# A change to a kernel

A Trainium2 kernel in raw Bass. Each change is traced through the code before it is run; then its result is given, and at the end why.

## The inputs

From the reference program:

~~~python
D_MODEL = 2048
BATCH = 1
SEQ = 256
DEPTH = 2
N_A_LAYERS = DEPTH // 2
N_B_LAYERS = DEPTH - N_A_LAYERS
EXPAND = 2
D_INNER = EXPAND * D_MODEL
HG_KEY_DIM = 128
HG_HEADS = D_MODEL // HG_KEY_DIM
HG_KEY_TOTAL = HG_HEADS * HG_KEY_DIM
HG_VAL_DIM = D_INNER // HG_HEADS
HG_CHUNK = 64
MLA_HEADS = 32
Q_LORA = 768
KV_LORA = 512
NOPE_DIM = 128
ROPE_DIM = 64
V_DIM = 128
ATTN_BLOCK = 128
ROPE_THETA = 10000.0
EPS = 1e-6
kernel_name = "yoco_hgrn2_mla_hybrid"
_drawn_inputs = setup_inputs
def setup_inputs(seed: int = 0) -> dict:
    key = jax.random.key(seed)
    ks = jax.random.split(key, 20)
    def w(k, shape, fan_in):
        return jax.random.normal(k, shape, jnp.float32) * fan_in ** -0.5
    def gain(k, shape):
        return 1.0 + 0.02 * jax.random.normal(k, shape, jnp.float32)
    hg_in_cols = 2 * HG_KEY_TOTAL + 2 * D_INNER
    return {
        "x": jax.random.normal(ks[0], (BATCH, SEQ, D_MODEL), jnp.float32),
        "norm_g": gain(ks[1], (DEPTH, D_MODEL)),
        "hg_w_in": w(ks[2], (N_A_LAYERS, D_MODEL, hg_in_cols), D_MODEL),
        "hg_g_norm": gain(ks[3], (N_A_LAYERS, HG_VAL_DIM)),
        "hg_w_out": w(ks[4], (N_A_LAYERS, D_INNER, D_MODEL), D_INNER),
        "hg_lb": 0.5 * jax.random.normal(ks[5], (DEPTH, HG_KEY_TOTAL), jnp.float32),
        "kv_in_norm_g": gain(ks[6], (D_MODEL,)),
        "w_kv_down": w(ks[7], (D_MODEL, KV_LORA + ROPE_DIM), D_MODEL),
        "kv_norm_g": gain(ks[8], (KV_LORA,)),
        "w_kv_up": w(ks[9], (KV_LORA, MLA_HEADS * (NOPE_DIM + V_DIM)), KV_LORA),
        "mla_w_in": w(ks[10], (N_B_LAYERS, D_MODEL, Q_LORA + D_INNER), D_MODEL),
        "mla_q_norm_g": gain(ks[11], (N_B_LAYERS, Q_LORA)),
        "mla_w_q_up": w(ks[12], (N_B_LAYERS, Q_LORA, MLA_HEADS * (NOPE_DIM + ROPE_DIM)), Q_LORA),
        "mla_w_out": w(ks[13], (N_B_LAYERS, D_INNER, D_MODEL), D_INNER),
        "final_norm_g": gain(ks[14], (D_MODEL,)),
    }
def setup_inputs(seed=0):
    import zlib
    import numpy as np
    out = dict(_drawn_inputs(seed))
    spreads = {}
    factors = {'hg_g_norm': 5.983,
     'kv_in_norm_g': 8.0,
     'kv_norm_g': 8.0,
     'mla_q_norm_g': 8.0,
     'final_norm_g': 2.785}
    for name, (base, spread) in spreads.items():
        noise = np.random.default_rng([zlib.crc32(name.encode()), seed]).standard_normal(out[name].shape)
        drawn = base * np.exp(spread * noise) if base else spread * noise
        out[name] = __import__('jax').numpy.asarray(drawn.astype(out[name].dtype))
    for name, factor in factors.items():
        out[name] = (out[name] * factor).astype(out[name].dtype)
    return out
~~~

## The kernel

This version passes the check below. Parts that the changes do not touch are left out, as marked.

~~~python
import concourse.bass as bass
from concourse import mybir
from contextlib import ExitStack
TOKENS = 256
TILES = TOKENS // 128
D_MODEL = 2048
D_INNER = 4096
KEY_DIM = 128
HG_HEADS = 16
HG_VAL = 256
MLA_HEADS = 32
Q_LORA = 768
KV_LORA = 512
NOPE = 128
ROPE = 64
V_DIM = 128
EPS = 1e-6
ATT_SCALE = float(NOPE + ROPE) ** -0.5
MASKED = -1e30
SMALLEST_F = 1e-19
KT = D_MODEL // 128
KT_INNER = D_INNER // 128
KT_Q = Q_LORA // 128
KT_C = KV_LORA // 128
UNIT = 1024
UNIT_Q = 1152
RING = 4
AHEAD = 3
STEPS = 8
A_UNITS = 24
B_UNITS = 16
GROUPS = D_MODEL // 512
O_UNITS = KT_INNER // 2
KV_UNITS = 8
CQ_UNITS = 12
ROPE_UNITS = 2
C_UNITS = KV_UNITS + CQ_UNITS + ROPE_UNITS
# ... lines 38 to 42 left out
UNITS = OUT0 + GROUPS * O_UNITS
LEVELS = 8
LEVELS_AT = 9
SCORES_AT = (18, 19)
OUT_AT = 22
CONST_COLS = 128 + 128 + 256 + 256 + 384
LEVEL_COLS = (LEVELS - 1) * 128
MASK_COLS = LEVEL_COLS + 2 * 128
PAIR = 2 * TOKENS
GAIN_COLS = 3 * KT + KT_C + KT_Q + 2 + 2 * HG_HEADS
def build(nc, w_a, w_o, w_c, w_bkv, w_bq, w_bg, w_out, x, consts, masks, gains, final_g, out, h_store):
    fp32 = mybir.dt.float32
    f32r = mybir.dt.float32r
    ALU = mybir.AluOpType
    ACT = mybir.ActivationFunctionType
    AX = mybir.AxisListType
    ds = bass.ds
    ctx = ExitStack()
    with ctx:
        def sb(name, shape, dt=fp32, stack=ctx):
            return stack.enter_context(nc.sbuf_tensor(name, shape, dt))
        def sem(name):
            return ctx.enter_context(nc.semaphore(name))
# ... lines 66 to 90 left out
        r_x = sb("r_x", [128, TILES])
# ... lines 92 to 98 left out
        a_mem = ExitStack()
        h = sb("h", [128, TILES, D_MODEL], stack=a_mem)
        h_flat = h[:, :, :].rearrange("p t n -> p (t n)")
        qk_dec = h_flat.rearrange("p (l e r t) -> p l e r t", l=LEVELS, e=2, r=2)
        mask_sb = sb("mask_sb", [128, MASK_COLS], stack=a_mem)
        lb_tmp = sb("lb_tmp", [128, 3, HG_HEADS], stack=a_mem)
        lb = sb("lb", [128, HG_HEADS], stack=a_mem)
        one_lb = sb("one_lb", [128, HG_HEADS], stack=a_mem)
        kq = sb("kq", [128, 2 * PAIR], stack=a_mem)
        ranges = sb("ranges", [128, 2 * PAIR], stack=a_mem)
        level_scores = sb("level_scores", [128, LEVEL_COLS], stack=a_mem)
        both_tiles = sb("both_tiles", [128, 2, 128], stack=a_mem)
        att = sb("att", [128, 2, TILES, 128], stack=a_mem)
        cross_own = sb("cross_own", [128, 2 * 128 + 2 * TILES], stack=a_mem)
        cross = cross_own[:, 0:256].rearrange("p (e t) -> p e t", e=2)
        own = cross_own[:, 256:256 + 2 * TILES]
        val = sb("val", [128, TILES, 512], stack=a_mem)
        gate = sb("gate", [128, TILES, 512], stack=a_mem)
        a_mem.close()
        b_mem = ExitStack()
        cT_hi = sb("cT_hi", [128, KT_C, TOKENS], f32r, stack=b_mem)
        cT_lo = sb("cT_lo", [128, KT_C, TOKENS], f32r, stack=b_mem)
        cqT_hi = sb("cqT_hi", [128, KT_Q, TOKENS], f32r, stack=b_mem)
        cqT_lo = sb("cqT_lo", [128, KT_Q, TOKENS], f32r, stack=b_mem)
        k_nope = sb("k_nope", [128, 4, TOKENS], stack=b_mem)
        q_nope = sb("q_nope", [128, 4, TOKENS], stack=b_mem)
# ... lines 125 to 139 left out
        f_mem = ExitStack()
        h_fin = sb("h_fin", [128, TILES, D_MODEL], stack=f_mem)
        final_sb = sb("final_sb", [128, D_MODEL], stack=f_mem)
        f_mem.close()
        ps = ctx.enter_context(nc.psum_tensor("ps", [128, 8 * 512], fp32))
        def bank(b, n=1):
            return ps[:, b * 512:(b + n) * 512]
        raw_ready = [sem(f"raw_ready{i}") for i in range(RING)]
        x_ready = [sem(f"x_ready{g}") for g in range(GROUPS)]
        ident_ready = sem("ident_ready")
        gain_ready = sem("gain_ready")
        const_ready = sem("const_ready")
        x_again = [sem(f"x_again{g}") for g in range(GROUPS)]
        h_stored = sem("h_stored")
        h_back = [sem(f"h_back{g}") for g in range(GROUPS)]
        gain_back = sem("gain_back")
        out_stored = sem("out_stored")
        hi_ready = sem("hi_ready")
        lo_ready = sem("lo_ready")
# ... lines 159 to 183 left out
        own_ready = sem("own_ready")
        cross_done = sem("cross_done")
        masked_ready = sem("masked_ready")
        summed = sem("summed")
        parted = sem("parted")
        cross_ready = sem("cross_ready")
        score_done = sem("score_done")
        att_ready = sem("att_ready")
        val_ready = sem("val_ready")
        o_done = sem("o_done")
        o_sq = sem("o_sq")
        o_ms = sem("o_ms")
        o_norm = sem("o_norm")
        gsig_ready = sem("gsig_ready")
        silu_ready = sem("silu_ready")
        y_ready = sem("y_ready")
        yturn_done = sem("yturn_done")
        y_hi = sem("y_hi")
        y_lo = sem("y_lo")
# ... lines 203 to 243 left out
        def slot(base, n):
            return (base + n) % RING
        def known(v):
            return isinstance(v, int)
        def lo_part(dve, dst, src, gain, high):
            return dve.scalar_tensor_tensor(out=dst, in0=src, scalar=gain, in1=high.bitcast(fp32),
                                            op0=ALU.mult, op1=ALU.subtract)
        def b_cols(n):
            return UNIT_Q if 4 <= n % B_UNITS < 8 else UNIT
        def half(ap, level, i):
            return ap.rearrange("p e (b i m) -> p e b i m", i=2, m=1 << level)[:, :, :, i, :]
        def q_side(mem, head=slice(0, 2)):
            return mem[:, :].rearrange("p (c e r n) -> p r e c n", c=2, e=2, r=2)[:, 1, head]
        def tile_side(mem, tile, side):
            return mem[:, :].rearrange("p (c e r n) -> p c r e n", c=2, e=2, r=2)[:, tile if side else 1 - tile, side]
        def tokens_half(tile, side, level):
            return half(tile_side(ranges, tile, side), level, side ^ tile)
        def last_token(ap, tile):
            m = ap.shape[-1]
            return ap[:, :, :, 0:1] if tile else ap[:, :, :, m - 1:m]
        def places(level, mem):
            dst = qk_dec[:, level].rearrange("p e r n -> p (e r) n")
            src = mem[:, :].rearrange("p (c x n) -> p c x n", c=2, n=128)
            if level == LEVELS - 1:
                return [(dst, src[:, 1])]
            return [(half(dst, level, 1 - c), half(src[:, c], level, 1 - c)) for c in range(2)]
# ... lines 270 to 283 left out
            width = UNIT // rows
            return [(gain[:, kt + e:kt + e + 1], slice(e * width, (e + 1) * width)) for e in range(rows)]
        def unit_number(base, i, per, n):
            return base + i * per + n if known(i) else base + n
        def x_bank(pair):
            return 2 + pair % 6
        @block.sync
        def _(sp):
            x_rows = x.rearrange("(t p) n -> p t n", p=128)
            def load_x(g, done):
                sp.dma_start(h[:, :, g * 512:(g + 1) * 512], x_rows[:, :, g * 512:(g + 1) * 512]).then_inc(done, 16)
            def load(unit, s, src, cols):
                if not known(unit) or unit >= RING:
                    sp.wait_ge(lo_ready, unit - (RING - 1))
                sp.dma_start(w_raw[:, s, 0:cols], src).then_inc(raw_ready[s], 16)
            sp.dma_start(ident, consts[:, 0:128]).then_inc(ident_ready, 16)
            load(0, 0, w_a[0], UNIT)
            load_x(0, x_ready[0])
            sp.dma_start(gain_sb[:, :], gains).then_inc(gain_ready, 16)
            for n in range(1, GROUPS):
                load_x(n, x_ready[n])
                load(n, n, w_a[n], UNIT)
            for n in range(RING, 2 * RING):
                load(n, n - RING, w_a[n], UNIT)
            sp.dma_start(const_sb[:, 128:], consts[:, 128:]).then_inc(const_ready, 16)
            sp.dma_start(mask_sb[:, :], masks).then_inc(const_ready, 16)
            with sp.Fori(2, STEPS * A_UNITS // RING) as i:
                for n in range(RING):
                    load(i * RING + n, n, w_a[i * RING + n], UNIT)
            for n in range(RING):
                load(WO0 + n, slot(WO0, n), w_o[n], UNIT)
            sp.wait_ge(cross_done, STEPS)
            def store_stream(g):
                sp.wait_ge(h_ready, TILES * (g + 1))
                cols = slice(g * 512, (g + 1) * 512)
                sp.dma_start(h_store.rearrange("(t p) n -> p t n", p=128)[:, :, cols], h[:, :, cols]).then_inc(h_stored, 16)
            for i in range(1, GROUPS * O_UNITS // RING):
                if i >= 6 and (i - 6) % 4 == 0:
# ... lines 322 to 334 left out
            for n in range(2 * RING):
                load(OUT0 + n, slot(OUT0, n), w_out[n], UNIT)
            sp.wait_ge(yb_lo, STEPS)
            sp.wait_ge(h_stored, 16 * GROUPS)
            for i in range(2, GROUPS * O_UNITS // RING):
                if i < 2 + GROUPS:
                    cols = slice((i - 2) * 512, (i - 1) * 512)
                    sp.dma_start(h_fin[:, :, cols], h_store.rearrange("(t p) n -> p t n", p=128)[:, :, cols]).then_inc(h_back[i - 2], 16)
                if i == 2 + GROUPS:
                    sp.dma_start(final_sb[:, :], final_g.partition_broadcast(128)).then_inc(gain_back, 16)
                for n in range(RING):
                    load(OUT0 + i * RING + n, slot(OUT0, n), w_out[i * RING + n], UNIT)
            for part in range(TILES * GROUPS):
                tile, g = divmod(part, GROUPS)
                cols = slice(g * 512, (g + 1) * 512)
                sp.wait_ge(fin_scaled, part + 1)
                sp.dma_start(out[0, tile * 128:(tile + 1) * 128, cols], h_fin[:, tile, cols]).then_inc(out_stored, 16)
            sp.wait_ge(out_stored, TILES * GROUPS * 16)
        @block.gpsimd
        def _(pool):
            pool.memset(minus_half[:, :], -0.5).then_inc(half_ready, 1)
            pool.wait_ge(half_ready, 1)
            def rsqrt(dst, n, done):
                pool.tensor_tensor(dst[:, 0:n], ms[:, 0:n], minus_half[:, 0:n], ALU.pow).then_inc(done, 1)
            pool.wait_ge(mean_done, 1)
            rsqrt(r_x, TILES, norm_ready)
            def a_step(j):
                k_sides = ranges[:, :].rearrange("p (x r n) -> p r x n", r=2, n=128)[:, 0]
                pool.memset(k_sides, 0.0).then_inc(behind_clear, 1)
                pool.wait_ge(behind_clear, j + 1)
                for level in range(LEVELS - 1):
                    pool.wait_ge(decay_ready, j * LEVELS + (level + 1))
                    m = 1 << level
                    shape = [128, 2, 64 // m, m]
                    for tile in range(TILES):
                        to_end, to_token = tokens_half(tile, 0, level), tokens_half(tile, 1, level)
                        last = pool.tensor_tensor(to_end, to_end, last_token(to_token, tile).to_broadcast(shape), ALU.add)
                    last.then_inc(behind_added, 1)
                    pool.wait_ge(behind_added, j * (LEVELS - 1) + (level + 1))
                    for tile in range(TILES):
                        to_token = tokens_half(tile, 1, level)
                        earlier = half(tile_side(ranges, tile, 1), level, tile)
                        last = pool.tensor_tensor(to_token, to_token, last_token(earlier, tile).to_broadcast(shape), ALU.add)
                    last.then_inc(range_ready, 1)
                    if level < LEVELS - 2:
                        pool.wait_ge(range_ready, j * (LEVELS - 1) + (level + 1))
                pool.wait_ge(o_ms, j + 1)
                rsqrt(rnorm, 4, o_norm)
            with pool.Fori(0, STEPS) as j:
                a_step(j)
            pool.wait_ge(mean_done, 2)
            rsqrt(r_h, TILES, norm_ready)
            pool.wait_ge(c_ms, 2)
            pool.wait_ge(y_ready, STEPS)
            rsqrt(rnorm, TILES, c_norm)
            pool.wait_ge(c_ms, 4)
            pool.wait_ge(c_scaled, TILES)
            rsqrt(rnorm, TILES, c_norm)
            pool.wait_ge(mean_done, 3)
            rsqrt(rnorm, TILES, fin_norm)
        @block.scalar
        def _(act):
            def split_hi(base, i, per, n, cols=UNIT):
                s = slot(base, n)
                turn = (base + n - s) // RING + 1
                act.wait_ge(raw_ready[s], i * (per // RING * 16) + 16 * turn)
                if not known(i) or base + i * per + n >= RING:
                    act.wait_ge(unit_done, i * per + (base + n - RING + 1))
                for gain, at in unit_gains(unit_number(base, i, per, n)) or [(1.0, slice(0, cols))]:
                    last = act.activation(w_hi[:, s, at], w_raw[:, s, at], ACT.Copy, scale=gain)
                last.then_inc(hi_ready, 1)
            def mean(n, src, width, done):
                act.activation(ms[:, 0:n], src, ACT.Copy, scale=1.0 / width, bias=EPS).then_inc(done, 1)
            def c_mean(src, square, done):
                for t in range(TILES):
                    act.activation(ms[:, t:t + 1], src[:, t:t + 1], ACT.Copy, scale=r_h2[:, square, t:t + 1],
                                   bias=EPS).then_inc(done, 1)
            def x_hi(pair):
                act.wait_ge(turned, pair + 1)
                for e in range(2):
                    kt = 2 * pair + e
                    act.activation(nT_hi[:, kt, :], bank(x_bank(pair))[:, e * TOKENS:(e + 1) * TOKENS], ACT.Copy,
                                   scale=g_hg[:, kt:kt + 1]).then_inc(n_hi, 1)
            def x_squares(g):
                act.wait_ge(x_ready[g], 16)
                for t in range(TILES):
                    if g:
                        act.wait_ge(sq_done, TILES * g + t - 1)
                    act.activation((kq, level_scores)[t][:, 0:512], h[:, t, g * 512:(g + 1) * 512], ACT.Square,
                                   accum_out=sums[:, 8 + 4 * t + g:9 + 4 * t + g]).then_inc(sq_done, 1)
            split_hi(A0, 0, A_UNITS, 0)
            act.wait_ge(gain_ready, 16)
            x_hi(0)
            x_hi(1)
            for n in range(1, AHEAD):
                split_hi(A0, 0, A_UNITS, n)
            def y_out(jp):
                def gate_sigmoid():
                    act.wait_ge(unit_done, jp * A_UNITS + A_UNITS)
                    for t in range(TILES):
                        last = act.activation(gate[:, t, :], bank(4 + t), ACT.Sigmoid, scale=r_x[:, t:t + 1])
                    last.then_inc(gsig_ready, 1)
                def turned_hi():
                    act.wait_ge(yturn_done, jp + 1)
                    for c in range(4):
                        last = act.activation(aT_hi[:, ds(jp * 4 + c, 1), :], ps[:, 4 * 512 + c * 256:4 * 512 + (c + 1) * 256],
                                              ACT.Copy, scale=g_o[:, c % 2:c % 2 + 1])
                    last.then_inc(y_hi, 1)
                return gate_sigmoid, turned_hi
            def a_step(j, first):
                if not first:
                    gate_sigmoid, turned_hi = y_out(j - 1)
                for n in range(A_UNITS):
                    split_hi(A0, j, A_UNITS, n + AHEAD)
                    if first and n + 2 < KT // 2:
                        x_hi(n + 2)
                    if first and n == 3:
                        act.wait_ge(lb_step, 3)
                        act.activation(lb_tmp[:, 0:2, :], lb_tmp[:, 0:2, :], ACT.Exp).then_inc(lb_exp, 1)
                    if first and 2 <= n < 2 + GROUPS:
                        x_squares(n - 2)
                    if first and n == 6:
                        act.wait_ge(h_sum, 1)
                        mean(TILES, h_sums[:, :], D_MODEL, mean_done)
                    if n == 0 and not first:
                        gate_sigmoid()
                    if n == 2 and not first:
                        turned_hi()
                    if n == 7:
                        act.wait_ge(f_ready, j + 1)
                        for tile in range(TILES):
                            last = act.activation(tile_side(kq, tile, 0), tile_side(ranges, tile, 1), ACT.Sigmoid, scale=-1.0)
                        last.then_inc(sig_ready, 1)
                        act.wait_ge(sig_ready, j * 2 + 1)
                        act.activation(q_side(ranges), q_side(ranges), ACT.Sigmoid).then_inc(sig_ready, 1)
                    if n == 8:
                        act.wait_ge(sig_clamped, j + 1)
                        if first:
                            act.wait_ge(lb_step, 7)
                        for e in range(2):
                            head = q_side(ranges, e)
                            act.activation(head, head, ACT.Ln, scale=one_lb[:, ds(j * 2 + e, 1)],
                                           bias=lb[:, ds(j * 2 + e, 1)]).then_inc(logf_ready, 1)
                    if LEVELS_AT <= n < LEVELS_AT + LEVELS:
                        level = n - LEVELS_AT
                        if level == 0:
                            act.wait_ge(logf_ready, j * 2 + 2)
                            act.wait_ge(behind_clear, j + 1)
                        else:
                            act.wait_ge(range_ready, j * (LEVELS - 1) + level)
                        for into, tokens in places(level, ranges):
                            last = act.activation(into, tokens, ACT.Exp)
                        last.then_inc(decay_ready, 1)
                    if n == 17:
                        act.wait_ge(unit_done, j * A_UNITS + 16)
                        for t in range(TILES):
                            last = act.activation(val[:, t, :], bank(2 + t), ACT.Copy, scale=r_x[:, t:t + 1])
                        last.then_inc(val_ready, 1)
                    if n == OUT_AT:
                        act.wait_ge(o_done, j + 1)
                        act.wait_ge(att_ready, j + 1)
                        for i in range(4):
                            last = act.activation(ps[:, i * 256:(i + 1) * 256], ps[:, 6 * 512 + i * 256:6 * 512 + (i + 1) * 256],
                                                  ACT.Square, accum_out=sums[:, i:i + 1])
                        last.then_inc(o_sq, 1)
                        act.wait_ge(o_sq, j + 1)
                        mean(4, sums[:, 0:4], HG_VAL, o_ms)
            a_step(0, True)
            with act.Fori(1, STEPS) as j:
                a_step(j, False)
            def h_squares(g, stream, done):
                for t in range(TILES):
                    act.wait_ge(h_ready, TILES * (done - 1) + t + 1)
                    act.activation(bank(6 + t), stream[:, t, g * 512:(g + 1) * 512], ACT.Square,
                                   accum_out=sums[:, 8 + 4 * t + g:9 + 4 * t + g]).then_inc(h_sq, 1)
            def turned_stream_hi(g):
                act.wait_ge(stream_turned, g + 1)
                act.activation(nT_hi[:, 4 * g:4 * g + 4, :].rearrange("p c t -> p (c t)"), bank(4, 2),
                               ACT.Copy).then_inc(stream_hi, 1)
            gate_sigmoid, turned_hi = y_out(STEPS - 1)
            for g in range(GROUPS):
# ... lines 516 to 525 left out
            for n in range(C_UNITS):
# ... lines 527 to 542 left out
                if n == 11:
                    act.wait_ge(c_turned, 1)
                    act.wait_ge(h_stored, 16 * GROUPS)
                    for kt in range(KT_C):
                        act.activation(cT_hi[:, kt, :], ps[:, kt * TOKENS:(kt + 1) * TOKENS], ACT.Copy,
                                       scale=g_c[:, kt:kt + 1]).then_inc(c_hi, 1)
                if n == KV_UNITS + CQ_UNITS - 1:
                    act.wait_ge(unit_done, KV0 + KV_UNITS + CQ_UNITS)
# ... lines 551 to 557 left out
            def yb_out(jp):
                def gate_sigmoid():
                    act.wait_ge(unit_done, jp * B_UNITS + (B0 + B_UNITS))
                    for t in range(TILES):
                        last = act.activation(gate_b[:, t, :], bank(2 + t), ACT.Sigmoid, scale=r_h[:, t:t + 1])
                    last.then_inc(gbsig_ready, 1)
                def turned_hi():
                    act.wait_ge(ybturn_done, jp + 1)
                    act.activation(aT_hi[:, ds(jp * 4, 4), :].rearrange("p c t -> p (c t)"), bank(6, 2), ACT.Copy).then_inc(yb_hi, 1)
                return gate_sigmoid, turned_hi
            def b_step(j, first):
# ... lines 569 to 619 left out
        def _(dve):
            def split_lo(base, i, per, n, cols=UNIT):
                s = slot(base, n)
                dve.wait_ge(hi_ready, i * per + (base + n + 1))
                gains = unit_gains(unit_number(base, i, per, n))
                if gains is None:
                    last = dve.tensor_tensor(w_lo[:, s, 0:cols], w_raw[:, s, 0:cols], w_hi[:, s, 0:cols].bitcast(fp32),
                                             ALU.subtract)
                for gain, at in gains or []:
                    last = lo_part(dve, w_lo[:, s, at], w_raw[:, s, at], gain, w_hi[:, s, at])
                last.then_inc(lo_ready, 1)
            def x_lo(pair):
                dve.wait_ge(n_hi, 2 * pair + 2)
                for e in range(2):
                    kt = 2 * pair + e
                    lo_part(dve, nT_lo[:, kt, :], bank(x_bank(pair))[:, e * TOKENS:(e + 1) * TOKENS], g_hg[:, kt:kt + 1],
                            nT_hi[:, kt, :]).then_inc(n_lo, 1)
            def layer_logits():
                dve.tensor_tensor(lb_tmp[:, 2, :], lb_in[:, 0:HG_HEADS], lb_in[:, HG_HEADS:], ALU.max).then_inc(lb_step, 1)
                dve.wait_ge(lb_step, 1)
                for layer in range(2):
                    dve.tensor_tensor(lb_tmp[:, layer, :], lb_in[:, layer * HG_HEADS:(layer + 1) * HG_HEADS],
                                      lb_tmp[:, 2, :], ALU.subtract).then_inc(lb_step, 1)
            def lower_bounds():
                dve.wait_ge(lb_exp, 1)
                dve.tensor_tensor(lb_tmp[:, 2, :], lb_tmp[:, 0, :], lb_tmp[:, 1, :], ALU.add).then_inc(lb_step, 1)
                dve.wait_ge(lb_step, 4)
                dve.reciprocal(lb_tmp[:, 2, :], lb_tmp[:, 2, :]).then_inc(lb_step, 1)
                dve.wait_ge(lb_step, 5)
                dve.tensor_tensor(lb[:, :], lb_tmp[:, 0, :], lb_tmp[:, 2, :], ALU.mult).then_inc(lb_step, 1)
                dve.wait_ge(lb_step, 6)
                dve.tensor_scalar(one_lb[:, :], lb[:, :], -1.0, 1.0, ALU.mult, ALU.add).then_inc(lb_step, 1)
            def factor_diagonal(r, norm):
                dve.wait_ge(norm_ready, norm)
                for t in range(TILES):
                    last = dve.tensor_scalar(diag[:, t * 128:(t + 1) * 128], ident, r[:, t:t + 1], None, ALU.mult)
                last.then_inc(diag_ready, 1)
            def take_factor(b, norm):
                dve.wait_ge(factor_done, norm)
                dve.tensor_copy(row_factor[:, :], bank(b)[:, 0:TOKENS]).then_inc(factor_ready, 1)
                dve.wait_ge(factor_ready, norm)
            def by_factor(dst, src, heads):
                return dve.tensor_tensor(dst.rearrange("p (i t) -> p i t", i=heads), src.rearrange("p (i t) -> p i t", i=heads),
                                         row_factor[:, None, :].to_broadcast([128, heads, TOKENS]), ALU.mult)
            def stream_sum(squares_done, squares, done):
                dve.wait_ge(squares_done, squares)
                dve.tensor_reduce(h_sums[:, :], sums[:, 8:16].rearrange("p (t g) -> p t g", t=TILES), AX.X,
                                  ALU.add).then_inc(h_sum, 1)
# ... lines 668 to 674 left out
            def y_out(jp):
                def gated():
                    dve.wait_ge(gsig_ready, jp + 1)
                    for t in range(TILES):
                        last = dve.scalar_tensor_tensor(out=gate[:, t, :], in0=bank(4 + t), scalar=r_x[:, t:t + 1],
                                                        in1=gate[:, t, :], op0=ALU.mult, op1=ALU.mult)
                    last.then_inc(silu_ready, 1)
                    dve.wait_ge(silu_ready, jp + 1)
                    dve.wait_ge(o_norm, jp + 1)
                    for t in range(TILES):
                        for e in range(2):
                            cols = gate[:, t, e * HG_VAL:(e + 1) * HG_VAL]
                            i = 2 * t + e
                            last = dve.scalar_tensor_tensor(
                                out=cols, in0=ps[:, 6 * 512 + i * HG_VAL:6 * 512 + (i + 1) * HG_VAL],
                                scalar=rnorm[:, i:i + 1], in1=cols, op0=ALU.mult, op1=ALU.mult)
                    last.then_inc(y_ready, 1)
                def turned_lo():
                    dve.wait_ge(y_hi, jp + 1)
                    for c in range(4):
                        last = lo_part(dve, aT_lo[:, ds(jp * 4 + c, 1), :], ps[:, 4 * 512 + c * 256:4 * 512 + (c + 1) * 256],
                                       g_o[:, c % 2:c % 2 + 1], aT_hi[:, ds(jp * 4 + c, 1), :])
                    last.then_inc(y_lo, 1)
                return gated, turned_lo
            def a_step(j, first):
                def decayed(level):
                    dve.wait_ge(decay_ready, j * LEVELS + (level + 1))
                    if level == 0:
                        dve.wait_ge(k_ready, j + 1)
                    for into, tokens in places(level, kq):
                        last = dve.tensor_tensor(into, into, tokens, ALU.mult)
                    last.then_inc(qk_ready, 1)
                def take_scores(head):
                    base = (6, 0)[head] * 512
                    dve.wait_ge(score_done, j * 2 + (head + 1))
                    if head or not first:
                        dve.wait_ge(summed, j * 2 + head)
                    dve.tensor_tensor(level_scores[:, :], ps[:, base:base + LEVEL_COLS], mask_sb[:, 0:LEVEL_COLS],
                                      ALU.mult).then_inc(masked_ready, 1)
                    dve.wait_ge(masked_ready, j * 2 + (head + 1))
                    dve.tensor_reduce(both_tiles[:, head, :], level_scores[:, :].rearrange("p (l t) -> p t l", l=LEVELS - 1),
                                      AX.X, ALU.add).then_inc(summed, 1)
                    dve.wait_ge(summed, j * 2 + (head + 1))
                    dve.tensor_tensor(att[:, head, :, :], both_tiles[:, head, None, :].to_broadcast([128, TILES, 128]),
                                      mask_sb[:, LEVEL_COLS:].rearrange("p (t n) -> p t n", t=TILES),
                                      ALU.mult).then_inc(parted, 1)
                def add_own():
                    dve.wait_ge(cross_done, j + 1)
                    dve.tensor_copy(cross_own[:, :], bank(2)[:, 0:256 + 2 * TILES]).then_inc(cross_ready, 1)
                    dve.wait_ge(cross_ready, j + 1)
                    dve.wait_ge(parted, j * 2 + 2)
                    for head in range(2):
                        for tile in range(TILES):
                            i = TILES * head + tile
                            scores = att[:, head, tile, :]
                            last = dve.scalar_tensor_tensor(out=scores, in0=ident, scalar=own[:, i:i + 1], in1=scores,
                                                            op0=ALU.mult, op1=ALU.add)
                    last.then_inc(att_ready, 1)
                if not first:
                    gated, turned_lo = y_out(j - 1)
                for n in range(A_UNITS):
                    split_lo(A0, j, A_UNITS, n + AHEAD)
                    if first and n + 2 < KT // 2:
                        x_lo(n + 2)
                    if first and n == 2:
                        layer_logits()
                    if first and n == 4:
# ... lines 742 to 750 left out
                    if n == 7:
# ... lines 752 to 754 left out
                        for mem, b, done in ((ranges, 1, f_ready), (kq, 0, q_ready)):
                            dve.tensor_tensor(q_side(mem), bank(b).rearrange("p (e t n) -> p e t n", e=2, t=TILES),
                                              row_factor[:, :].rearrange("p (t n) -> p t n", t=TILES)[:, None]
                                              .to_broadcast([128, 2, TILES, 128]), ALU.mult).then_inc(done, 1)
                    if n == 8:
                        dve.wait_ge(sig_ready, j * 2 + 2)
# ... lines 761 to 768 left out
                        decayed(n - LEVELS_AT)
                    if n == LEVELS_AT + LEVELS:
                        dve.wait_ge(qk_ready, j * LEVELS + LEVELS)
                        for tile in range(TILES):
                            k_mem = tile_side(kq, tile, 0)
                            last = dve.tensor_tensor(k_mem, k_mem, tile_side(kq, tile, 1), ALU.mult)
                        last.then_inc(own_ready, 1)
                    if n in SCORES_AT:
                        take_scores(SCORES_AT.index(n))
                    if n == SCORES_AT[1]:
                        add_own()
            a_step(0, True)
            with dve.Fori(1, STEPS) as j:
                a_step(j, False)
            def residual(g, stream, loaded, banks, done):
                dve.wait_ge(loaded, 16)
                dve.wait_ge(unit_done, done)
                for t in range(TILES):
                    cols = stream[:, t, g * 512:(g + 1) * 512]
                    dve.tensor_tensor(cols, bank(banks + t), cols, ALU.add).then_inc(h_ready, 1)
            def turned_stream_lo(g):
                dve.wait_ge(stream_hi, g + 1)
                dve.tensor_tensor(nT_lo[:, 4 * g:4 * g + 4, :].rearrange("p c t -> p (c t)"), bank(4, 2),
                                  nT_hi[:, 4 * g:4 * g + 4, :].rearrange("p c t -> p (c t)").bitcast(fp32),
                                  ALU.subtract).then_inc(stream_lo, 1)
            gated, turned_lo = y_out(STEPS - 1)
            for g in range(GROUPS):
# ... lines 796 to 864 left out
                def turned_lo():
                    dve.wait_ge(yb_hi, jp + 1)
                    dve.tensor_tensor(aT_lo[:, ds(jp * 4, 4), :].rearrange("p c t -> p (c t)"), bank(6, 2),
                                      aT_hi[:, ds(jp * 4, 4), :].rearrange("p c t -> p (c t)").bitcast(fp32),
                                      ALU.subtract).then_inc(yb_lo, 1)
# ... lines 870 to 947 left out
        def _(pe):
            def natural(base, i, per, n, xT, kts, cols, banks, first, last):
                s = slot(base, n)
                pe.wait_ge(lo_ready, i * per + (base + n + 1))
                for e, kt in enumerate(kts):
                    w = slice(e * cols, (e + 1) * cols)
                    for t in range(TILES):
# ... lines 955 to 958 left out
                        mm = pe.matmul(acc, xT[1][:, kt, tile], w_hi[:, s, w], start=False,
                                       stop=last and e == len(kts) - 1)
                return mm.then_inc(unit_done, 1)
            def turned_out(base, i, per, n, xT, parts):
                s = slot(base, n)
                pe.wait_ge(lo_ready, i * per + (base + n + 1))
                for place, kt, at, first, last in parts:
                    w = slice(place * 128, (place + 1) * 128)
                    acc = ps[:, at:at + TOKENS]
                    pe.matmul(acc, w_hi[:, s, w], xT[0][:, kt, :], start=first, stop=False, skip_group_check=True)
                    pe.matmul(acc, w_hi[:, s, w], xT[1][:, kt, :], start=False, stop=False, skip_group_check=True)
                    mm = pe.matmul(acc, w_lo[:, s, w], xT[0][:, kt, :], start=False, stop=last, skip_group_check=True)
                return mm.then_inc(unit_done, 1)
            nT = (nT_hi, nT_lo)
            aT = (aT_hi, aT_lo)
            cT = (cT_hi, cT_lo)
            cqT = (cqT_hi, cqT_lo)
            def turn_x(pair):
                pe.wait_ge(x_ready[pair // 2], 16)
                if pair >= 6:
                    pe.wait_ge(n_lo, 2 * (pair - 6) + 2)
                for e in range(2):
                    for t in range(TILES):
                        at = x_bank(pair) * 512 + e * TOKENS + t * 128
                        kt = 2 * pair + e
                        mm = pe.transpose(ps[:, at:at + 128], h[:, t, kt * 128:(kt + 1) * 128], ident)
                mm.then_inc(turned, 1)
            def turn_stream(g):
                pe.wait_ge(h_ready, TILES * (g + 1))
                if g:
                    pe.wait_ge(stream_lo, g)
                for c in range(4):
                    for t in range(TILES):
                        at = 4 * 512 + c * TOKENS + t * 128
                        mm = pe.transpose(ps[:, at:at + 128], h[:, t, (4 * g + c) * 128:(4 * g + c + 1) * 128], ident)
                mm.then_inc(stream_turned, 1)
            def factor_rows(b, norm):
                pe.wait_ge(diag_ready, norm)
                pe.matmul(bank(b)[:, 0:TOKENS], ones[:, :], diag[:, :], start=True, stop=True).then_inc(factor_done, 1)
            pe.wait_ge(ident_ready, 16)
            turn_x(0)
            turn_x(1)
            def turn_y(src, first_bank, done):
                for c in range(4):
                    for t in range(TILES):
                        at = first_bank * 512 + c * TOKENS + t * 128
                        mm = pe.transpose(ps[:, at:at + 128], src[:, t, c * 128:(c + 1) * 128], ident)
                mm.then_inc(done, 1)
            def a_step(j, first):
                def scores(head):
                    pe.wait_ge(qk_ready, j * LEVELS + LEVELS)
                    base = (6, 0)[head] * 512
                    for level in range(LEVELS - 1):
                        mm = pe.matmul(ps[:, base + level * 128:base + (level + 1) * 128], qk_dec[:, level, head, 0, :],
                                       qk_dec[:, level, head, 1, :], start=True, stop=True)
                    mm.then_inc(score_done, 1)
                def cross_and_own():
                    pe.wait_ge(val_ready, j + 1)
                    pe.wait_ge(own_ready, j + 1)
                    for head in range(2):
                        pe.matmul(bank(2)[:, head * 128:(head + 1) * 128], qk_dec[:, LEVELS - 1, head, 0, :],
                                  qk_dec[:, LEVELS - 1, head, 1, :], start=True, stop=True)
                        for tile in range(TILES):
                            i = 256 + TILES * head + tile
                            mm = pe.matmul(bank(2)[:, i:i + 1], tile_side(kq, tile, 0)[:, head], ones[:, 0:1],
                                           start=True, stop=True)
                    mm.then_inc(cross_done, 1)
                for n in range(A_UNITS):
                    u = n % 8
                    kts = (2 * u, 2 * u + 1)
                    if n < 8:
                        if first:
                            pe.wait_ge(n_lo, 2 * u + 2)
                        elif n == 0:
                            pe.wait_ge(o_sq, j)
                        parts = [(4 * e + m, kts[e], m * TOKENS, u == 0 and e == 0 and m % 2 == 0, u == 7 and e == 1)
                                 for e in range(2) for m in range(4)]
                        turned_out(A0, j, A_UNITS, n, nT, parts)
                        if first and n + 2 < KT // 2:
                            turn_x(n + 2)
                        if first and n == 7:
                            factor_rows(6, 1)
                    elif n < 16:
                        if n == 8 and not first:
                            pe.wait_ge(val_ready, j)
                        natural(A0, j, A_UNITS, n, nT, kts, 512, (2, 3), u == 0, u == 7)
                    else:
                        if n == 16 and not first:
                            pe.wait_ge(y_lo, j)
                        natural(A0, j, A_UNITS, n, nT, kts, 512, (4, 5), u == 0, u == 7)
                    if n == 2 and not first:
                        pe.wait_ge(y_ready, j)
                        turn_y(gate, 4, yturn_done)
                    if n in SCORES_AT:
                        scores(SCORES_AT.index(n))
                    if n == SCORES_AT[1]:
                        cross_and_own()
                    if n == OUT_AT:
                        pe.wait_ge(att_ready, j + 1)
                        for e in range(2):
                            v = slice(e * HG_VAL, (e + 1) * HG_VAL)
                            pe.matmul(bank(6)[:, v], att[:, e, 0, :], val[:, 0, v], start=True, stop=True)
                            pe.matmul(bank(7)[:, v], cross[:, e, :], val[:, 0, v], start=True, stop=False)
                            mm = pe.matmul(bank(7)[:, v], att[:, e, 1, :], val[:, 1, v], start=False, stop=True)
                        mm.then_inc(o_done, 1)
            a_step(0, True)
            with pe.Fori(1, STEPS) as j:
                a_step(j, False)
            def project(base, h_before, y_count, extra, turn):
                for g in range(GROUPS):
                    for n in range(O_UNITS):
                        if g == 0 and n == 0:
                            extra(0)
# ... lines 1072 to 1081 left out
            def wo_banks(g):
                if g == 0:
                    pe.wait_ge(o_sq, STEPS)
                else:
                    pe.wait_ge(val_ready, STEPS)
            def wo_turn(g):
                if g == 0:
                    pe.wait_ge(y_ready, STEPS)
                    turn_y(gate, 4, yturn_done)
                else:
                    turn_stream(g - 1)
            project(WO0, 0, y_lo, wo_banks, wo_turn)
            def rotated(dst, src):
                return pe.matmul(dst, rotate, src, start=True, stop=True)
            for n in range(C_UNITS):
# ... lines 1097 to 1119 left out
                if n == 11:
                    pe.wait_ge(c_scaled, 2)
                    for kt in range(KT_C):
                        for t in range(TILES):
                            at = kt * TOKENS + t * 128
                            mm = pe.transpose(ps[:, at:at + 128], c_nat[:, t, kt * 128:(kt + 1) * 128], ident)
                    mm.then_inc(c_turned, 1)
            def b_step(j, first):
                def head_scores(pair):
# ... lines 1129 to 1139 left out
                def turn_probs(pair):
                    pe.wait_ge(p_ready, j * 2 + (pair + 1))
                    for i in range(2):
                        for c in range(3):
                            at = (4 + 2 * pair + i) * 512 + c * 128
                            mm = pe.transpose(ps[:, at:at + 128], prob[:, i, c * 128:(c + 1) * 128], ident)
                    mm.then_inc(pturn_done, 1)
                def weigh_values(pair):
                    pe.wait_ge(pT_ready, j * 2 + (pair + 1))
                    for i in range(2):
                        v = slice((2 * pair + i) * V_DIM, (2 * pair + i + 1) * V_DIM)
                        at = (4 + pair) * 512 + i * 256
                        pe.matmul(ps[:, at:at + 128], probT[:, i, 0:128], v_sb[:, 0, v], start=True, stop=True)
                        pe.matmul(ps[:, at + 128:at + 256], probT[:, i, 128:256], v_sb[:, 0, v], start=True, stop=False)
                        mm = pe.matmul(ps[:, at + 128:at + 256], probT[:, i, 256:384], v_sb[:, 1, v], start=False, stop=True)
                    mm.then_inc(pv_done, 1)
# ... lines 1156 to 1222 left out
            def out_banks(g):
                if g == 1:
                    pe.wait_ge(bsilu_ready, STEPS)
            def out_turn(g):
                if g == 0:
                    pe.wait_ge(yb_ready, STEPS)
                    turn_y(gate_b, 6, ybturn_done)
            project(OUT0, GROUPS, yb_lo, out_banks, out_turn)
def token_order():
    import numpy as np
    return np.concatenate([np.arange(128), np.arange(TOKENS - 1, 127, -1)])
def score_masks():
    import numpy as np
    s, t = np.arange(128)[:, None], np.arange(128)[None, :]
    masks = [(s ^ t) >> level == 1 for level in range(LEVELS - 1)] + [s < t, s > t]
    return np.ascontiguousarray(np.concatenate(masks, axis=1).astype(np.float32))
def constants():
# ... lines 1240 to 1247 left out
    ang = np.tile((pos[:, None] * freq[None, :]).astype(np.float32)[token_order()].T, (4, 1))
# ... lines 1249 to 1252 left out
def units(w, rows_per_unit, cols):
    import numpy as np
    k, n = w.shape
    a = w.reshape(k // (128 * rows_per_unit), rows_per_unit, 128, n // cols, cols)
    return np.ascontiguousarray(a.transpose(3, 0, 2, 1, 4)).reshape(n // cols, -1, 128, rows_per_unit * cols)
def by_column(v):
    return v.reshape(-1, 128).T
def kernel(x, norm_g, hg_w_in, hg_g_norm, hg_w_out, hg_lb, kv_in_norm_g, w_kv_down, kv_norm_g,
# ... lines 1261 to 1297 left out
    args = {k: nc.dram_tensor(k, v.shape, mybir.dt.from_np(v.dtype), kind="ExternalInput").ap()
            for k, v in arrays.items()}
    args["out"] = nc.dram_tensor("out", (1, TOKENS, D_MODEL), mybir.dt.float32, kind="ExternalOutput").ap()
    args["h_store"] = nc.dram_tensor("h_store", (TOKENS, D_MODEL), mybir.dt.float32, kind="Internal").ap()
# ... lines 1302 to 1305 left out
~~~

## The check

Each version is built for the chip and then run in the instruction-level simulator with its race detector on. The run must end, and the outputs must be finite and agree with the reference within bounds. A version can fail by a data race, a semaphore race, a deadlock, NaN or inf, wrong values, a read of memory that it has not written, or a refusal by the build. The simulator fills memory that was never written with NaN and refuses most reads of bytes that still belong to an earlier tile. The race detector takes semaphore waits and drains, with what follows from them, as order. Queue order serves between TensorE's matmuls and transposes, except in the row-tile case below; on another engine it does not order a compute instruction's write after an earlier compute instruction's read, whatever the distance. It also counts as data races, when nothing orders them, two engines on one PSUM bank and 32-partition quadrant, reads included; two matmuls from different row tiles of one tiling mode into one bank and quadrant; and two Pool instructions in which different Q7 cores both read or both write the same 16 partitions, the cores being counted from each operand's start partition. A wait on an engine's compute instruction covers its earlier compute instructions. Most reads of SBUF or PSUM bytes last written under another tensor's name are refused, padding included.

## Change 1, to the kernel above

~~~diff
--- before.py
+++ after.py
@@ -106,13 +106,20 @@
         one_lb = sb("one_lb", [128, HG_HEADS], stack=a_mem)
         kq = sb("kq", [128, 2 * PAIR], stack=a_mem)
         ranges = sb("ranges", [128, 2 * PAIR], stack=a_mem)
-        level_scores = sb("level_scores", [128, LEVEL_COLS], stack=a_mem)
+        levels_mem = ExitStack()
+        level_scores = sb("level_scores", [128, LEVEL_COLS], stack=levels_mem)
+        levels_mem.close()
+        att_lo = sb("att_lo", [128, 2, TILES, 128], f32r, stack=a_mem)
+        cross_lo = sb("cross_lo", [128, 2, 128], f32r, stack=a_mem)
+        sb("levels_rest", [128, LEVEL_COLS - (2 * TILES + 2) * 128], stack=a_mem)
         both_tiles = sb("both_tiles", [128, 2, 128], stack=a_mem)
-        att = sb("att", [128, 2, TILES, 128], stack=a_mem)
+        att = ranges[:, 0:512].rearrange("p (e t n) -> p e t n", e=2, t=TILES)
         cross_own = sb("cross_own", [128, 2 * 128 + 2 * TILES], stack=a_mem)
-        cross = cross_own[:, 0:256].rearrange("p (e t) -> p e t", e=2)
+        att_hi = sb("att_hi", [128, 2, TILES, 128], f32r, stack=a_mem)
+        cross_hi = sb("cross_hi", [128, 2, 128], f32r, stack=a_mem)
         own = cross_own[:, 256:256 + 2 * TILES]
-        val = sb("val", [128, TILES, 512], stack=a_mem)
+        val_hi = sb("val_hi", [128, TILES, 512], f32r, stack=a_mem)
+        val_lo = sb("val_lo", [128, TILES, 512], f32r, stack=a_mem)
         gate = sb("gate", [128, TILES, 512], stack=a_mem)
         a_mem.close()
         b_mem = ExitStack()
@@ -146,6 +153,7 @@
             return ps[:, b * 512:(b + n) * 512]
         raw_ready = [sem(f"raw_ready{i}") for i in range(RING)]
         x_ready = [sem(f"x_ready{g}") for g in range(GROUPS)]
+        x_first = sem("x_first")
         ident_ready = sem("ident_ready")
         gain_ready = sem("gain_ready")
         const_ready = sem("const_ready")
@@ -190,6 +198,9 @@
         score_done = sem("score_done")
         att_ready = sem("att_ready")
         val_ready = sem("val_ready")
+        vlo_ready = sem("vlo_ready")
+        own_added = sem("own_added")
+        att_rounded = sem("att_rounded")
         o_done = sem("o_done")
         o_sq = sem("o_sq")
         o_ms = sem("o_ms")
@@ -290,16 +301,18 @@
         @block.sync
         def _(sp):
             x_rows = x.rearrange("(t p) n -> p t n", p=128)
-            def load_x(g, done):
-                sp.dma_start(h[:, :, g * 512:(g + 1) * 512], x_rows[:, :, g * 512:(g + 1) * 512]).then_inc(done, 16)
+            def load_x(g, done, cols=slice(0, 512)):
+                cols = slice(g * 512 + cols.start, g * 512 + cols.stop)
+                sp.dma_start(h[:, :, cols], x_rows[:, :, cols]).then_inc(done, 16)
             def load(unit, s, src, cols):
                 if not known(unit) or unit >= RING:
                     sp.wait_ge(lo_ready, unit - (RING - 1))
                 sp.dma_start(w_raw[:, s, 0:cols], src).then_inc(raw_ready[s], 16)
             sp.dma_start(ident, consts[:, 0:128]).then_inc(ident_ready, 16)
+            load_x(0, x_first, slice(0, 256))
             load(0, 0, w_a[0], UNIT)
-            load_x(0, x_ready[0])
             sp.dma_start(gain_sb[:, :], gains).then_inc(gain_ready, 16)
+            load_x(0, x_ready[0], slice(256, 512))
             for n in range(1, GROUPS):
                 load_x(n, x_ready[n])
                 load(n, n, w_a[n], UNIT)
@@ -416,6 +429,8 @@
                     act.activation(nT_hi[:, kt, :], bank(x_bank(pair))[:, e * TOKENS:(e + 1) * TOKENS], ACT.Copy,
                                    scale=g_hg[:, kt:kt + 1]).then_inc(n_hi, 1)
             def x_squares(g):
+                if g == 0:
+                    act.wait_ge(x_first, 16)
                 act.wait_ge(x_ready[g], 16)
                 for t in range(TILES):
                     if g:
@@ -488,8 +503,13 @@
                     if n == 17:
                         act.wait_ge(unit_done, j * A_UNITS + 16)
                         for t in range(TILES):
-                            last = act.activation(val[:, t, :], bank(2 + t), ACT.Copy, scale=r_x[:, t:t + 1])
+                            last = act.activation(val_hi[:, t, :], bank(2 + t), ACT.Copy, scale=r_x[:, t:t + 1])
                         last.then_inc(val_ready, 1)
+                    if n == SCORES_AT[1]:
+                        act.wait_ge(own_added, j + 1)
+                        act.activation(att_hi[:, :, :, :], att[:, :, :, :], ACT.Copy)
+                        act.activation(cross_hi[:, :, :].rearrange("p e n -> p (e n)"), cross_own[:, 0:256],
+                                       ACT.Copy).then_inc(att_rounded, 1)
                     if n == OUT_AT:
                         act.wait_ge(o_done, j + 1)
                         act.wait_ge(att_ready, j + 1)
@@ -729,6 +749,11 @@
                             scores = att[:, head, tile, :]
                             last = dve.scalar_tensor_tensor(out=scores, in0=ident, scalar=own[:, i:i + 1], in1=scores,
                                                             op0=ALU.mult, op1=ALU.add)
+                    last.then_inc(own_added, 1)
+                    dve.wait_ge(att_rounded, j + 1)
+                    for lo, whole, high in ((att_lo[:, :, :, :], att[:, :, :, :], att_hi[:, :, :, :]),
+                                            (cross_lo[:, :, :], cross_own[:, 0:256].rearrange("p (e n) -> p e n", e=2), cross_hi[:, :, :])):
+                        last = dve.tensor_tensor(lo, whole, high.bitcast(fp32), ALU.subtract)
                     last.then_inc(att_ready, 1)
                 if not first:
                     gated, turned_lo = y_out(j - 1)
@@ -775,6 +800,11 @@
                         last.then_inc(own_ready, 1)
                     if n in SCORES_AT:
                         take_scores(SCORES_AT.index(n))
+                    if n == 17:
+                        dve.wait_ge(val_ready, j + 1)
+                        for t in range(TILES):
+                            last = lo_part(dve, val_lo[:, t, :], bank(2 + t), r_x[:, t:t + 1], val_hi[:, t, :])
+                        last.then_inc(vlo_ready, 1)
                     if n == SCORES_AT[1]:
                         add_own()
             a_step(0, True)
@@ -974,7 +1004,7 @@
             cT = (cT_hi, cT_lo)
             cqT = (cqT_hi, cqT_lo)
             def turn_x(pair):
-                pe.wait_ge(x_ready[pair // 2], 16)
+                pe.wait_ge(x_ready[pair // 2] if pair else x_first, 16)
                 if pair >= 6:
                     pe.wait_ge(n_lo, 2 * (pair - 6) + 2)
                 for e in range(2):
@@ -1013,7 +1043,7 @@
                                        qk_dec[:, level, head, 1, :], start=True, stop=True)
                     mm.then_inc(score_done, 1)
                 def cross_and_own():
-                    pe.wait_ge(val_ready, j + 1)
+                    pe.wait_ge(vlo_ready, j + 1)
                     pe.wait_ge(own_ready, j + 1)
                     for head in range(2):
                         pe.matmul(bank(2)[:, head * 128:(head + 1) * 128], qk_dec[:, LEVELS - 1, head, 0, :],
@@ -1057,9 +1087,14 @@
                         pe.wait_ge(att_ready, j + 1)
                         for e in range(2):
                             v = slice(e * HG_VAL, (e + 1) * HG_VAL)
-                            pe.matmul(bank(6)[:, v], att[:, e, 0, :], val[:, 0, v], start=True, stop=True)
-                            pe.matmul(bank(7)[:, v], cross[:, e, :], val[:, 0, v], start=True, stop=False)
-                            mm = pe.matmul(bank(7)[:, v], att[:, e, 1, :], val[:, 1, v], start=False, stop=True)
+                            at0, at1, cross = ([hi, lo] for hi, lo in ((att_hi[:, e, 0, :], att_lo[:, e, 0, :]),
+                                                                      (att_hi[:, e, 1, :], att_lo[:, e, 1, :]),
+                                                                      (cross_hi[:, e, :], cross_lo[:, e, :])))
+                            for b, pairs in ((6, ((at0, 0),)), (7, ((cross, 0), (at1, 1)))):
+                                for k, (a, t) in enumerate(pairs):
+                                    pe.matmul(bank(b)[:, v], a[0], val_hi[:, t, v], start=k == 0, stop=False)
+                                    pe.matmul(bank(b)[:, v], a[0], val_lo[:, t, v], start=False, stop=False)
+                                    mm = pe.matmul(bank(b)[:, v], a[1], val_hi[:, t, v], start=False, stop=k == len(pairs) - 1)
                         mm.then_inc(o_done, 1)
             a_step(0, True)
             with pe.Fori(1, STEPS) as j:
~~~

### Trace

1. The diff, hunk by hunk.
 - Memory: `level_scores` moves to `levels_mem`, which closes at once. `att_lo`, `cross_lo` and `levels_rest` follow. `att` becomes a view of `ranges[:, 0:512]`. `att_hi`, `cross_hi` and `val_lo` are new, and `val` becomes `val_hi`.
 - Semaphores: `x_first`, `vlo_ready`, `own_added`, `att_rounded`.
 - sync: `load_x` gains `cols`, and group 0 is loaded in two halves.
 - scalar: `x_squares(0)` also waits on `x_first`; `val_hi` is written at n=17; `att_hi` and `cross_hi` are written at n=19.
 - vector: `add_own` gains `own_added`, a wait on `att_rounded` and two subtractions; n=17 gains `val_lo` from banks 2 and 3.
 - tensor: `turn_x(0)` waits on `x_first`; `cross_and_own` waits on `vlo_ready`; the n=22 products become f32r triples in banks 6 and 7.

2. Does the overlay stay within the old bytes? `LEVEL_COLS` is 7*128 = 896. `att_lo` takes 512 columns, `cross_lo` 256 and `levels_rest` 128, which is 896. `both_tiles` therefore starts where the region ends.

3. Is any byte of that region read under the wrong name? `x_squares` only writes `level_scores`. In each step the mask multiply writes all 896 columns before the reduce reads them. The subtractions write all of `att_lo` and `cross_lo` before the matmuls read them. No read crosses names.

4. Is the overlay ordered? `att_lo` is written after head 1's reduce, which `dve.wait_ge(summed, j * 2 + (head + 1))` covers. In step j+1 `level_scores` is rewritten after `score_done`; that increment is on a matmul issued behind the n=22 matmuls of step j, and the Trainium skill states that matmuls complete in program order. So `att_lo` has been read by then.

5. Could `att` on columns 0 to 511 of `ranges` destroy live decay data? The layout is (c e r n), so these columns are c=0. Pool's last pass is level 6, and its `range_ready` reaches 7j+7. The scalar engine waits for that before level 7, which reads c=1 only, then raises `decay_ready` to 8j+8. `decayed(7)` waits for 8j+8 at n=16. The first `att` write is at n=18, after every read of c=0.

6. Could the next step overwrite `att` too early? Pool's memset of `k_sides` hits columns 0..127 and 256..383. Pool reaches it only after `pool.wait_ge(o_ms, j + 1)`. The scalar engine raises `o_ms` after `act.wait_ge(att_ready, j + 1)`, and `att_ready` follows the last subtraction; its own read for `att_hi` lies behind `att_rounded`, which the subtractions waited for. The q-side write by the vector engine at n=7 is a write after its own earlier read. Queue order would not serve, but the `hi_ready` waits in `split_lo` do: scalar increments issued after n=22 carry its wait on `att_ready`. The range between n=22 and n=7 of the next step contains such units. Ordered.

7. `val` path. At n=17 the scalar engine waits for `unit_done` 24j+16, reads banks 2 and 3 and raises `val_ready`. The vector engine waits for j+1, then reads the same banks, so the two readers do not overlap. The next TensorE write to bank 2 is in `cross_and_own`, behind `vlo_ready`. Bank 3 is next written at unit 8 of the following step, later on the same queue than that wait. Between, TensorE uses banks 4 and 5, then 6, 7, 0 and 1.

8. Reuse of `val_hi` and `val_lo` in step j+1: the write waits for `unit_done` 24(j+1)+16, a matmul behind step j's products. TensorE had also waited on `vlo_ready`, so the vector read of the old `val_hi` is covered. `val_lo` follows through `val_ready`. For `att_hi` and `cross_hi`, `own_added` follows `cross_done` of the new step, again behind the old products.

9. Is there a cycle at n=17 to 19? Scalar n=17 first runs `split_hi` of unit 20, needing `unit_done` 17 in step 0, then raises `val_ready`. Units 16 to 20 are split by vector n=17, so TensorE is not held by it. Vector raises `vlo_ready` 1. At n=19 scalar splits unit 22, needing `unit_done` 19, before it waits on `own_added`; vector's `split_lo` of unit 22 is thus fed. TensorE runs unit 19, `scores(1)` and `cross_and_own`. Vector takes the scores, gets `cross_done`, raises `own_added`; scalar raises `att_rounded`; vector raises `att_ready`. The same holds with j=4 (`own_added` 5) and j=7 (8). No cycle.

10. Are the rounding and subtraction ordered? `own_added` is on the last of four adds and covers the earlier three and the `cross_own` copy. `att_rounded` is on the second scalar instruction and covers the first. The subtractions' reads of vector-written `att` return through that wait.

11. Accumulation at n=22. For e=0, bank 6 gets three matmuls with start on the first and stop on the third; bank 7 gets six, start only at k=0, a[0]. Then e=1 uses columns 256..511. The Trainium skill's PSUM page says a starting matmul clears bits over the whole bank and quadrants; e=0's groups are complete by then, and data stays. `cross` with `val` tile 0 and `at1` with tile 1 match the old products; only lo*lo is missing, which is small.

12. Operand legality. Matmul operands are all f32r, 128-column stationary, 256 moving columns, within a bank. `lo_part` for `val_lo` has one PSUM tensor input. The subtractions bitcast the high part as `split_lo` does; shapes [128,2,2,128] and [128,2,128] agree. Three free dimensions are already used by the q-side multiply.

13. x loading. `x_first` covers columns 0..255, which are kt 0 and 1 for `turn_x(0)`. `turn_x(1)` reads 256..511 behind `x_ready[0]`. `x_squares(0)` waits on both. The default `cols` keeps the other loads whole. The `x_ready[0]` DMA is later than `x_first`, but each has its own semaphore, so no completion order is assumed.

14. Space. Growth is `val_lo` 4096 plus `cross_hi` 1024, 5120 bytes; `att_hi` replaces the old `att`. The printed A region becomes 50512 bytes. The permanent tensors and parts of the B region are declared in lines left out, so a total cannot be formed. The weight rings and transposed activations suggest it is not roomy, and this remains a residual risk. The B tensors may now overlay differently, but their late writers follow `yturn_done`, `y_hi` and the output-projection waits; `h` keeps its place at the start.

15. Weighing: no fault follows from the printed lines. The riskiest new access is `att` inside `ranges`, against Pool's memset of the next step; `pool.wait_ge(o_ms, j + 1)` closes it, together with `decay_ready` before the first write. The forecast is a pass, with the unseen space total as the main doubt.

Verdict before the run: it passes the check (chance of passing: 82 in 100).

### Result

The version passed the check.

## Why change 1 passed

A near version failed with a semaphore race:

~~~text
SemaphoreRace: PE (I-3080) waits for semaphore $104 x_ready0 >= 16, which can be met by SP (I-53) (incremented it to 16) and also by SP (I-56) (incremented it to 32): on hardware the wait may pass after either.
~~~

From that version to this one:

~~~diff
--- before.py
+++ after.py
@@ -154,4 +154,5 @@
         raw_ready = [sem(f"raw_ready{i}") for i in range(RING)]
         x_ready = [sem(f"x_ready{g}") for g in range(GROUPS)]
+        x_first = sem("x_first")
         ident_ready = sem("ident_ready")
         gain_ready = sem("gain_ready")
@@ -309,5 +310,5 @@
                 sp.dma_start(w_raw[:, s, 0:cols], src).then_inc(raw_ready[s], 16)
             sp.dma_start(ident, consts[:, 0:128]).then_inc(ident_ready, 16)
-            load_x(0, x_ready[0], slice(0, 256))
+            load_x(0, x_first, slice(0, 256))
             load(0, 0, w_a[0], UNIT)
             sp.dma_start(gain_sb[:, :], gains).then_inc(gain_ready, 16)
@@ -429,5 +430,7 @@
                                    scale=g_hg[:, kt:kt + 1]).then_inc(n_hi, 1)
             def x_squares(g):
-                act.wait_ge(x_ready[g], 16 if g else 32)
+                if g == 0:
+                    act.wait_ge(x_first, 16)
+                act.wait_ge(x_ready[g], 16)
                 for t in range(TILES):
                     if g:
@@ -1002,5 +1005,5 @@
             cqT = (cqT_hi, cqT_lo)
             def turn_x(pair):
-                pe.wait_ge(x_ready[pair // 2], 32 if pair == 1 else 16)
+                pe.wait_ge(x_ready[pair // 2] if pair else x_first, 16)
                 if pair >= 6:
                     pe.wait_ge(n_lo, 2 * (pair - 6) + 2)
~~~

The easiest place to break is the split load of x group 0. Two DMAs now fill `h` columns 0 to 255 and 256 to 511, and TensorE should start on the first half alone. The near version put both on `x_ready[0]`, with a wait of 16 for pair 0 and 32 for pair 1. The message says `x_ready0 >= 16` "can be met by SP (I-53) (incremented it to 16) and also by SP (I-56) (incremented it to 32)". The DMA page gives the rule: two DMAs in flight that share one semaphore can together fill a count before the first has landed, because up to 16 engines finish independently.

The passing version writes `load_x(0, x_first, slice(0, 256))` and waits with `x_ready[pair // 2] if pair else x_first`. Each semaphore then has one DMA and one full count of 16. `turn_x(0)` reads kt 0 and 1 behind `x_first`; `turn_x(1)` reads kt 2 and 3 behind `x_ready[0]`. `x_squares(0)` needs all 512 columns and waits on both.

The other new risk, `att` inside `ranges`, is closed before its first write by level 7's `decay_ready` and afterwards by `pool.wait_ge(o_ms, j + 1)`, which follows `att_ready`. The pass settles nothing about the chip.

The trace in hindsight. The forecast was right. Step 13 decided it: "each has its own semaphore, so no completion order is assumed" is exactly what the near version lacked. The trace ranked `att` in `ranges` as the riskiest access instead; steps 5 and 6 close that from the printed waits. Recounted: 512 + 256 + 128 = 896 columns, growth 4096 + 1024 = 5120 bytes, printed A region 50512 bytes. Step 14 rested on left-out lines for the space total and the B tensors' writers; the result settles that the build found room and the simulator met no fault there.

To carry over. When one load is split into two DMAs so that a reader can start on the first part, check that no wait for the first part counts on a semaphore that the second DMA also increments, unless that increment is ordered after the wait or after the first DMA's increment, and that readers of the whole wait for both.
